# A change to a kernel

A Trainium2 kernel in raw Bass. Each change is traced through the code before it is run; then its result is given, and at the end why.

## The inputs

From the reference program:

~~~python
D_MODEL = 1024
BATCH = 1
SEQ = 256
DEPTH = 2
DEC_BATCH = 8
DEC_SEQ = 8
PAST_LEN = 2048
PAGE_SIZE = 128
D_MIX = D_MODEL
D_A = D_MIX // 2
N_A = 64
H_A = D_A // N_A
D_B = D_MIX - D_A
H_B = 4
DK_B = D_B // H_B
R_W = 64
R_A = 64
R_G = 128
RWKV_COLS = 3 * D_A + R_W + R_A + R_G
MLSTM_COLS = 4 * D_B + 2 * H_B
IN_COLS = RWKV_COLS + MLSTM_COLS
RWKV_SPLITS = [D_A, 2 * D_A, 3 * D_A, 3 * D_A + R_W, 3 * D_A + R_W + R_A]
MLSTM_SPLITS = [2 * D_B, 3 * D_B, 4 * D_B, 4 * D_B + H_B]
CONV_W = 4
CHUNK = 64
D_FF = 2816
ALPHA = (2.0 * DEPTH) ** 0.25
BETA = (8.0 * DEPTH) ** -0.25
LN_EPS = 1e-5
GN_EPS = 64e-5
MH_EPS = 1e-6
kernel_name = 'hymba_rwkv7_mlstm_macaron_deepnorm_step'
~~~

The reference program's inputs, by name, type and shape:

~~~text
x_prompt: float32 [1, 256, 1024]
x_sample: float32 [8, 8, 1024]
state_shift: float32 [2, 8, 1792]
state_wkv: float32 [2, 8, 8, 64, 64]
state_conv: float32 [2, 8, 3, 1024]
state_C: float32 [2, 8, 4, 128, 128]
state_n: float32 [2, 8, 4, 128]
state_m: float32 [2, 8, 4]
ffn1_wg: float32 [2, 1024, 2816]
ffn1_wu: float32 [2, 1024, 2816]
ffn1_wd: float32 [2, 2816, 1024]
ln1_g: float32 [2, 1024]
ln1_b: float32 [2, 1024]
w_in: float32 [2, 1024, 3848]
mu_shift: float32 [2, 1792]
w0: float32 [2, 512]
w2: float32 [2, 64, 512]
a0: float32 [2, 512]
a2: float32 [2, 64, 512]
g2: float32 [2, 128, 512]
k_k: float32 [2, 512]
k_a: float32 [2, 512]
r_k: float32 [2, 8, 64]
gn_g: float32 [2, 512]
gn_b: float32 [2, 512]
conv_w: float32 [2, 4, 1024]
conv_b: float32 [2, 1024]
i_bias: float32 [2, 4]
f_bias: float32 [2, 4]
mh_g: float32 [2, 512]
w_out: float32 [2, 1024, 1024]
ln2_g: float32 [2, 1024]
ln2_b: float32 [2, 1024]
ffn2_wg: float32 [2, 1024, 2816]
ffn2_wu: float32 [2, 1024, 2816]
ffn2_wd: float32 [2, 2816, 1024]
ln3_g: float32 [2, 1024]
ln3_b: float32 [2, 1024]
~~~

## The kernel

This version passes the check below. Parts that the changes do not touch are left out, as marked.

~~~python
import math
from contextlib import ExitStack
import concourse.bass as bass
from concourse import mybir
ALU = mybir.AluOpType
ACT = mybir.ActivationFunctionType
F32 = mybir.dt.float32
F32R = mybir.dt.float32r
AX_X = mybir.AxisListType.X
P = 128
NEG = -1e30
E_HALF = math.exp(-0.5)
class Signal:
    def __init__(self, sem, n, head=0):
        self.sem, self.n, self.head = sem, n, head
    def by(self, L, k):
        return L * self.n + (self.head + k)
def hymba_kernel(nc, I, O):
    DEPTH, DM, FF = I["ffn1_wg"].shape
    TP = I["x_prompt"].shape[1]
    SB, ST, _ = I["x_sample"].shape
    TS = SB * ST
    T = TP + TS
    HA, NA = I["state_wkv"].shape[2:4]
# ... lines 25 to 28 left out
    ALPHA = (2.0 * DEPTH) ** 0.25
# ... lines 30 to 32 left out
    KT = DM // P
    NFF = FF // P
    CH = 64
    NPC = TP // CH
    NCH = NPC + 1
    NJ = DA // P
    NRW = 3 * NJ + 2
    NQK = 2 * DB // P
    NIN = NQK + 2 * HB + NRW
    RCOLS = I["mu_shift"].shape[1]
    GCOL = RCOLS + 4 * DB
    LEAD = CW - 1
    SEG = LEAD + ST
    S0C = LEAD + TP
    W = S0C + SB * SEG
# ... lines 48 to 50 left out
    RS = 4
# ... lines 52 to 54 left out
    WI = U1 + FFN
    WO = WI + NIN
    U2 = WO + KT
    NPOS = U2 + FFN
    LOOK = 3
# ... lines 60 to 66 left out
    with ExitStack() as ctx:
# ... lines 68 to 79 left out
            xl = split.enter_context(nc.sbuf_tensor("xl", [P, KT, T], F32R))
        spare = sb("spare", [P, 2 * KT * T])
        z = sb("z", [P, KT, T])
        ident = sb("ident", [P, P])
# ... lines 84 to 89 left out
        bmask = sb("bmask", [P, SB])
# ... lines 91 to 112 left out
        def area(at, *dims, rows=P, of=scratch):
            n = math.prod(dims)
            assert at + n <= of.shape[1], (at, dims)
            v = of[0:rows, at:at + n]
            if len(dims) == 1:
                return v
            names = " ".join(f"d{i}" for i in range(len(dims)))
            return v.rearrange(f"p ({names}) -> p {names}", **{f"d{i}": d for i, d in enumerate(dims)})
# ... lines 121 to 130 left out
        zflat = z[:, :, :].rearrange("p a b -> p (a b)")
# ... lines 132 to 149 left out
        ar = area(5384, NJ, NCH, 2, CH)
        bk = area(7944, NJ, NCH, 2, CH)
# ... lines 152 to 157 left out
        e2 = area(4 * T, NJ, T, of=zflat)
        pq_wide = area(16584, NQK - 1, W)
        pq_last = area(0, 1, W, of=zflat)
        pq = [pq_wide[:, n, :] for n in range(NQK - 1)] + [pq_last[:, 0, :]]
        NCQ = 3
        cq = [area((1 + i) * W, W, of=zflat) for i in range(NCQ)]
        scores = area(21064, NCH, NJ, 2, 2, CH)
        uv = area(16584, NCH, NJ, 2, CH)
        bkh = area(0, NJ, NCH, 2, CH, of=spare)
# ... lines 167 to 173 stand in the diff
        state = area(9224, 2, NJ, NA)
        sdec = area(9736, NJ, NA)
        rsb = area(9992, NJ, NA)
        ysq = area(10248, NJ, NA)
        rsb_s = area(20168, NJ, NA)
        ctail = area(9224, 2 * DB, rows=LEAD * (SB + 1))
        kt = area(0, NTT, HB, DK, of=ring)
        va = area(1536, NTT, HB, DK + 1, of=ring)
        rexp = area(3084, HB * P, of=ring)
        wexp = area(3596, HB, P, of=ring)
        num = area(4108, NTT, HB, DK + 1, of=ring)
        tail = area(6144, RCOLS, rows=SB + 1, of=ring)
        wkv_rows = area(6144, SB, NJ, NA, of=ring)
# ... lines 187 to 190 left out
        inter = area(27720, 36)
        hsq = area(0, 2 * HB * DK, of=spare)
        vmask = [area(1536, SB, DK, rows=TS, of=spare), area(15304, SB, DK, rows=TS)]
# ... lines 194 to 201 stand in the diff
        pwkv_out = area(7432, NJ, NA)
        ya = area(21064, NJ, T)
        PART = [slice(q * CH, (q + 1) * CH) for q in range(2)]
        bank = [ctx.enter_context(nc.psum_tensor(f"bank{i}", [P, 512], F32)) for i in range(8)]
        raw_in = [signal(f"raw_in{s}", 0) for s in range(RS)]
# ... lines 207 to 295 left out
        NLV = [6] * NPC + [3]
        NSTEP = sum(NLV)
        t1_mm = signal("t1_mm", NSTEP - NCH)
        t1_ready = signal("t1_ready", NSTEP)
        x_mm = signal("x_mm", NSTEP)
        x_copied = signal("x_copied", NSTEP)
# ... lines 302 to 313 left out
        y_ready = signal("y_ready", NPC)
        rs_ready = signal("rs_ready", 1)
        us_ready = signal("us_ready", 2)
        ys_ready = signal("ys_ready", 1)
        s_mm = signal("s_mm", NPC)
        s_ready = signal("s_ready", NPC)
        memory_terms = signal("memory_terms", NJ)
# ... lines 321 to 328 left out
        yb_hi = signal("yb_hi", 1)
        yb_split = signal("yb_split", 1)
# ... lines 331 to 349 left out
        def bcast(ap, dim, n):
            sh = list(ap.shape)
            sh[dim] = n
            return ap.broadcast_to(sh)
# ... lines 354 to 361 left out
        def heads4(b, at=0):
# ... lines 363 to 507 left out
        TAIL, VALUES, KEYS, RVS, ENDS, MEMS = 0, 4, 4 + NCH, 4 + 3 * NCH, 7 + 3 * NCH, 9 + 3 * NCH
        NSIDE = MEMS + SB // 2
        RV = ((0, 1), (2, 3), (NPC,))
        def side(pe, L, k):
# ... lines 512 to 516 left out
            if k < VALUES:
                for i, n in enumerate(range(4 * k, min(4 * k + 4, NRW))):
                    last = pe.transpose(b[0:SB + 1, i * P:(i + 1) * P], tails[:, n, :], ident[:, :])
            elif k < KEYS:
                c = k - VALUES
                for j in range(NJ):
                    for q, part in enumerate(PART):
                        last = pe.matmul(b[PART[1 - q], j * CH:(j + 1) * CH],
                                         rm[part, 2 * NJ + j, c * CH:(c + 1) * CH], ident[part, part],
                                         start=True, stop=True)
            elif k < RVS:
# ... lines 528 to 530 left out
                for j in range(NJ):
                    for kind in range(2):
                        last = pe.matmul(b[PART[q ^ kind], j * NA:(j + 1) * NA], bkh[PART[q], j, c, kind, :],
                                         ident[PART[q], PART[q]], start=True, stop=True)
# ... lines 535 to 543 stand in the diff
                    last = pe.transpose(b[0:LEAD * (SB + 1), i * P:(i + 1) * P],
                                        ends[:, 4 * (k - ENDS) + i, :, :].rearrange("p s j -> p (s j)"), ident[:, :])
            else:
                if k == MEMS:
                    pe.wait_ge(wkv_in.sem, wkv_in.by(L, 16))
                for i in range(2):
                    for j in range(NJ):
                        for part in PART:
                            at = (i * NJ + j) * NA
                            last = pe.matmul(b[part, at:at + NA], wkv_rows[part, 2 * (k - MEMS) + i, j, :],
# ... lines 554 to 590 stand in the diff
                pe.wait_ge(ab_ready.sem, ab_ready.by(L, 1))
            if c < 2:
                pe.wait_ge(out_ready.sem, out_ready.by(L, NIN - NRW - 2 + 2 * c))
            else:
                pe.wait_ge(score_ready.sem, score_ready.by(L, 2 * c - 2))
            for j in range(NJ):
                for q, part in enumerate(PART):
                    for kind in range(2):
                        mm = pe.matmul(bank[score_bank(c) + q][PART[q ^ kind], j * P:(j + 1) * P],
                                       bk[part, j, c, kind, :], ar[part, j, c, :, :].rearrange("p s t -> p (s t)"),
# ... lines 601 to 605 left out
        def own_part_of_y(pe, out, c):
            for j in range(NJ):
                for q, part in enumerate(PART):
                    last = pe.matmul(out[part, j * NA:(j + 1) * NA], scores[:, c, j, q, 1, :], uv[:, c, j, q, :],
                                     start=(j == 0), stop=False, skip_group_check=True)
            return last
        def samples_memory_products(pe, L):
            pe.wait_ge(side_copied.sem, side_copied.by(L, NSIDE))
            sums = bank[3][:, :].rearrange("p (j s t) -> p j s t", j=NJ, s=2)
            for j in range(NJ):
                for b in range(SB):
                    for q, part in enumerate(PART):
                        last = pe.matmul(sums[part, j, :, b * ST:(b + 1) * ST], s0[part, b, j, :],
                                         ar[part, j, NPC, :, b * ST:(b + 1) * ST], start=True, stop=True)
            last.then_inc(samples_mm.sem, 1)
# ... lines 621 to 635 stand in the diff
            pe.wait_ge(us_ready.sem, us_ready.by(L, 2))
            own_part_of_y(pe, bank[3], NPC)
            for j in range(NJ):
                for part in PART:
                    last = pe.matmul(bank[3][part, j * NA:(j + 1) * NA], s0sum[part, j, 1, :], ident[part, part],
                                     start=False, stop=True, skip_group_check=True)
            last.then_inc(samples_mm.sem, 1)
        def samples_memory_after(pe, L, j):
            if j == 0:
                pe.wait_ge(left_done.sem, left_done.by(L, NLEFT))
            pe.wait_ge(memory_terms.sem, memory_terms.by(L, j + 1))
            for q, part in enumerate(PART):
                pe.matmul(bank[4 + j][part, :], uv[:, NPC, j, q, :], bktm[j][q], start=True, stop=False,
                          skip_group_check=True)
            for b in range(SB):
                for q, part in enumerate(PART):
                    last = pe.matmul(bank[4 + j][part, b * NA:(b + 1) * NA], s0[part, b, j, :],
                                     decay[part, b, j, :], start=False, stop=(b == SB - 1), skip_group_check=True)
            last.then_inc(ss_mm.sem, 1)
        def recurrence(pe, L):
            for c in range(NPC):
                if c == 0:
                    pe.wait_ge(x_copied.sem, x_copied.by(L, NSTEP))
                    pe.wait_ge(side_copied.sem, side_copied.by(L, ENDS))
                    rhs = yr[:, slot(0), :, :]
# ... lines 661 to 668 stand in the diff
                        samples_memory_products(pe, L)
                    if c == 2:
                        samples_u(pe, L)
                    if c == 3:
                        samples_memory_after(pe, L, 0)
# ... lines 674 to 681 stand in the diff
                    side(pe, L, NSIDE - 1)
                    left_over(pe, L, NLEFT - 2)
                if c == 1:
# ... lines 685 to 691 left out
                for j in range(NJ):
                    for q, part in enumerate(PART):
                        last = pe.matmul(bank[0][part, (NJ + j) * NA:(NJ + j + 1) * NA], bkt[c][:, j, q, :],
                                         uv[:, c, j, q, :], start=True, stop=True)
                last.then_inc(s_mm.sem, 1)
                if c:
                    pe.wait_ge(y_ready.sem, y_ready.by(L, c))
                last = own_part_of_y(pe, bank[2], c)
                if c:
                    for j in range(NJ):
                        for part in PART:
                            last = pe.matmul(bank[2][part, j * NA:(j + 1) * NA], ar[part, j, c, 1, :],
# ... lines 704 to 707 left out
            pe.wait_ge(y_ready.sem, y_ready.by(L, NPC))
# ... lines 709 to 722 left out
        def tensor_mixers(pe, L):
# ... lines 724 to 735 left out
            pe.wait_ge(score_ready.sem, score_ready.by(L, 2 * NCH))
# ... lines 737 to 823 left out
        def copy_gate_columns(act, L):
            act.wait_ge(cols_turned.sem, cols_turned.by(L, 1))
            act.activation(n0[:, :, :], bank[4][:, 64:64 + SB * HB].rearrange("p (b h) -> p b h", b=SB), ACT.Copy)
            for n in range(NTT):
                rows = TT[n][1]
                src = bank[4][0:rows, n * 3 * HB:(n + 1) * 3 * HB].rearrange("p (q h) -> p q h", q=3)
# ... lines 830 to 839 left out
        def copy_values(act, L, n):
            rows = TT[n][1]
            act.wait_ge(kv_turned.sem, kv_turned.by(L, NTT + n + 1))
            act.activation(va[0:rows, n, :, 0:DK], bank[(7, 4, 5)[n]][0:rows, :].rearrange("p (h d) -> p h d", h=HB),
                           ACT.Copy).then_inc(kv_ready.sem, 1)
# ... lines 845 to 857 left out
        def copy_nums(act, L, n):
# ... lines 859 to 862 left out
            act.activation(num[0:rows, n, 3, :], bank[5][0:rows, 0:DK + 1], ACT.Copy).then_inc(num_ready.sem, 1)
# ... lines 864 to 869 left out
        def copy_side(act, L, k):
            act.wait_ge(side_mm.sem, side_mm.by(L, k + 1))
            b = bank[7]
            if k < VALUES:
                n = min(512, RCOLS - k * 512)
                last = act.activation(tail[:, k * 512:k * 512 + n], b[0:SB + 1, 0:n], ACT.Copy)
            elif k < KEYS:
                for q in range(2):
                    rows = PART[1 - q]
                    last = act.activation(uv[rows, k - VALUES, :, q, :], heads4(b)[rows], ACT.Copy)
            elif k < RVS:
                c, q = (k - KEYS) // 2, (k - KEYS) % 2
                last = act.activation(bkt[c][:, :, q, :], heads4(b), ACT.Copy)
            elif k < ENDS:
                chunks_ = RV[k - RVS]
                last = act.activation(yr[:, slot(chunks_[0]):slot(chunks_[-1]) + 1, :, :].rearrange(
                    "p c j v -> p (c j v)"), b[:, 0:len(chunks_) * NJ * NA], ACT.Copy)
            elif k < MEMS:
                i = k - ENDS
                last = act.activation(ctail[:, i * 512:(i + 1) * 512], b[0:LEAD * (SB + 1), :], ACT.Copy)
            else:
                i = k - MEMS
                last = act.activation(s0[:, 2 * i:2 * i + 2, :, :].rearrange("p b j v -> p (b j v)"), b[:, :],
                                      ACT.Copy)
            last.then_inc(side_copied.sem, 1)
# ... lines 895 to 903 stand in the diff
                    act.wait_ge(samples_mm.sem, samples_mm.by(L, 1))
                    act.activation(s0sum[:, :, :, :].rearrange("p j s t -> p (j s t)"), bank[3][:, :],
                                   ACT.Copy).then_inc(s0sum_ready.sem, 1)
                act.wait_ge(u_mm.sem, u_mm.by(L, c + 1))
                act.activation(uv[PART[1], c, :, 1, :], heads4(bank[1])[PART[1]], ACT.Copy).then_inc(u_ready.sem, 1)
                if c == 0:
                    copy_side(act, L, NSIDE - 1)
                if c == 2:
                    act.wait_ge(samples_mm.sem, samples_mm.by(L, 3))
                    act.activation(uv[PART[1], NPC, :, 1, :], heads4(bank[3])[PART[1]],
                                   ACT.Copy).then_inc(us_ready.sem, 1)
                act.wait_ge(y_mm.sem, y_mm.by(L, c + 1))
                act.activation(yr[:, slot(c), :, :], heads4(bank[2]), ACT.Copy).then_inc(y_ready.sem, 1)
                if c == 2:
                    act.wait_ge(samples_mm.sem, samples_mm.by(L, 4))
                    act.activation(yr[:, slot(NPC), :, :], heads4(bank[3]), ACT.Copy).then_inc(ys_ready.sem, 1)
                    act.wait_ge(left_done.sem, left_done.by(L, NLEFT))
                    act.activation(xh[:, NJ:KT, :], og[:, :, :], ACT.Copy).then_inc(yb_hi.sem, 1)
                    for n in range(LOOK):
                        split_hi(WO + n)
            for part in range(2):
                cols_ = slice(0, NPC * NJ) if part == 0 else slice(NPC * NJ, NCH * NJ)
                act.wait_ge(gvar_ready.sem, gvar_ready.by(L, part + 1))
                act.activation(gnst[:, 1, cols_], gnst[:, 1, cols_], ACT.Sqrt).then_inc(gsd_ready.sem, 1)
            for j in range(NJ):
                act.wait_ge(ss_mm.sem, ss_mm.by(L, j + 1))
                act.activation(wkv_out[:, :, j, :], bank[4 + j][:, :].rearrange("p (b k) -> p b k", b=SB),
                               ACT.Copy).then_inc(sw_ready.sem, 1)
            act.wait_ge(ss_mm.sem, ss_mm.by(L, NJ + 1))
            act.activation(pwkv_out[:, :, :], heads4(bank[4]), ACT.Copy).then_inc(sw_ready.sem, 1)
            for j in range(NJ):
                act.wait_ge(ya_ready.sem, ya_ready.by(L, j + 1))
                act.activation(xh[:, j, :], ya[:, j, :], ACT.Copy).then_inc(ya_hi.sem, 1)
# ... lines 937 to 964 left out
        def level_mask(lv):
            return bcast(lvmask[:, lv, :].rearrange("p (o t) -> p o t", o=1), 1, NJ)
# ... lines 967 to 989 left out
        def gate_sums(dve, L):
            tt, stt, ts = dve.tensor_tensor, dve.scalar_tensor_tensor, dve.tensor_scalar
# ... lines 992 to 1083 left out
        def conv(dve, L, n):
# ... lines 1085 to 1088 left out
            for j in range(CW):
                w = vec[:, V_CW + j * NQK + n:V_CW + j * NQK + n + 1]
                src = pq[n][:, j:j + W - LEAD]
# ... lines 1092 to 1105 left out
        def own_queries(dve, L, h):
            if h >= 2:
                dve.wait_ge(qm_used.sem, qm_used.by(L, h - 1))
            own = qm[h % 2].rearrange("p (b s) -> p b s", b=SB)[:, :, 0:ST]
# ... lines 1110 to 1150 left out
        def head_means(dve, L, g):
            rows, tiles, n, stat, heads, wide = head_views(g)
            tt, stt, ts = dve.tensor_tensor, dve.scalar_tensor_tensor, dve.tensor_scalar
# ... lines 1154 to 1168 left out
        def head_spreads(dve, L, g):
            rows, tiles, n, stat, heads, wide = head_views(g)
            tt, stt = dve.tensor_tensor, dve.scalar_tensor_tensor
# ... lines 1172 to 1224 left out
        def head_spread(dve, i):
            y = yr[:, i, :, :]
            mu, var_ = (gnst[:, k, i * NJ:(i + 1) * NJ] for k in range(2))
            dve.tensor_reduce(mu, y, AX_X, ALU.add)
            dve.drain()
            dve.tensor_scalar(mu, mu, 1.0 / NA, None, ALU.mult)
            dve.drain()
            dve.tensor_tensor(y, y, bcast(mu.rearrange("p (n o) -> p n o", o=1), 2, NA), ALU.subtract)
            dve.drain()
            dve.tensor_tensor(ysq[:, :, :], y, y, ALU.mult)
            dve.drain()
            dve.tensor_reduce(var_, ysq[:, :, :], AX_X, ALU.add)
            dve.drain()
            return dve.tensor_scalar(var_, var_, 1.0 / NA, GN_EPS, ALU.mult, ALU.add)
        def vector_recurrence(dve, L, split_lo):
            tt, stt = dve.tensor_tensor, dve.scalar_tensor_tensor
            for c in range(NPC):
                if c:
                    dve.wait_ge(r_mm.sem, r_mm.by(L, c))
                    tt(rsb[:, :, :], heads4(bank[0]), yr[:, slot(c), :, :], ALU.add).then_inc(r_ready.sem, 1)
                dve.wait_ge(u_mm.sem, u_mm.by(L, c + 1))
                dve.tensor_copy(uv[PART[0], c, :, 0, :], heads4(bank[1])[PART[0]]).then_inc(u_ready.sem, 1)
# ... lines 1247 to 1252 stand in the diff
                    last = dve.tensor_copy(state[:, 1, :, :], heads4(bank[0], 1))
                else:
                    last = tt(state[:, (c + 1) % 2, :, :], sdec[:, :, :], heads4(bank[0], 1), ALU.add)
                last.then_inc(s_ready.sem, 1)
                if c + 1 < NPC:
                    dve.drain()
                    tt(sdec[:, :, :], state[:, (c + 1) % 2, :, :],
                       bcast(dlast[:, :, c + 1:c + 2], 2, NA), ALU.mult)
# ... lines 1261 to 1264 left out
                if c == 1:
                    left_over_done(dve, L, NLEFT - 1)
                    dve.wait_ge(y_ready.sem, y_ready.by(L, 1))
                    head_spread(dve, slot(0))
# ... lines 1269 to 1287 stand in the diff
                dve.reciprocal(sd, sd)
# ... lines 1289 to 1294 stand in the diff
            for j in range(NJ):
                dve.drain()
                stt(out=ya[:, j, :], in0=ya[:, j, :], scalar=col(V_GB, j), in1=gg[:, j, :], op0=ALU.add,
# ... lines 1298 to 1304 left out
        def vector_mixers(dve, L, split_lo):
            tt = dve.tensor_tensor
            for c in range(NCH + 1):
                if c < NCH:
                    tri = scmask[:, 0 if c < NPC else 1, :, :].rearrange("p (o s) t -> p o (s t)", o=1)
                    for q in range(2):
                        dve.wait_ge(score_mm.sem, score_mm.by(L, 2 * c + q + 1))
                        tt(scores[:, c, :, q, :, :].rearrange("p j s t -> p j (s t)"),
                           bank[score_bank(c) + q][:, :].rearrange("p (j s) -> p j s", j=NJ), bcast(tri, 1, NJ),
                           ALU.mult).then_inc(score_ready.sem, 1)
                if c == 0:
                    dve.memset(va[:, :, :, DK:DK + 1], 1.0)
# ... lines 1317 to 1323 stand in the diff
                    tile_logs(dve, L, LOGS_AT.index(n))
                dve.wait_ge(t1_mm.sem, t1_mm.by(L, n - NCH + 1))
                tt(t1[:, c, :, :], heads4(bank[n % 2]), level_mask(lv), ALU.mult).then_inc(t1_ready.sem, 1)
                if n in PRODUCTS_AT:
                    tile_products(dve, L, PRODUCTS_AT.index(n))
                if n in ADDED_AT:
                    memory_added(dve, L, ADDED_AT.index(n))
                if n in QUERIES_AT:
                    own_queries(dve, L, 2 + QUERIES_AT.index(n))
                if n == INTER_AT:
                    inter_sums(dve, L)
                if n in MEANS_AT:
                    head_means(dve, L, MEANS_AT.index(n))
                if n in SPREADS_AT:
                    head_spreads(dve, L, SPREADS_AT.index(n))
# ... lines 1339 to 1343 left out
            vector_recurrence(dve, L, split_lo)
# ... lines 1345 to 1432 left out
        def start_layer(pool, L):
            at = 0
            lay = lambda w: w[bass.ds(L, 1)]
            for name, n in (("mu_shift", NRW), ("w0", NJ), ("a0", NJ), ("k_k", NJ), ("k_a", NJ), ("r_k", NJ),
                            ("gn_g", NJ), ("gn_b", NJ), ("mh_g", NJ), ("conv_b", NQK), ("conv_w", CW * NQK)):
                w = lay(I[name])
                if name == "r_k":
                    src = w.rearrange("l (j h) n -> (l j) (h n)", h=2)
                elif name == "conv_w":
                    src = w.rearrange("l c (n p) -> (l c n) p", p=P)
                else:
                    src = w.rearrange("l (n p) -> (l n) p", p=P)
                pool.dma_start(vrow1[at:at + n, :], src).then_inc(vrows_in.sem, 16)
                at += n
            assert at == NV1
            for i, name in enumerate(("ln1_g", "ln1_b", "ln2_g", "ln2_b", "ln3_g", "ln3_b")):
# ... lines 1449 to 1454 left out
        def load_small_weights(pool, L):
# ... lines 1456 to 1459 left out
            for q, at in enumerate((0, 32)):
                src = lay(I["w_in"])[:, :, GCOL + q * HB:GCOL + (q + 1) * HB].rearrange(
                    "l (k p) n -> p (l k) n", p=P)
                dma(gatew[:, :, at:at + HB], src).then_inc(gatew_in.sem, 16)
            for q, name in enumerate(("i_bias", "f_bias")):
# ... lines 1465 to 1468 left out
        def masked_values(pool, L, h):
            values = va[0:TS, 2, h, 0:DK].rearrange("t (o e) -> t o e", o=1)
            own = bmask[0:TS, :].rearrange("t (b o) -> t b o", o=1)
# ... lines 1472 to 1484 stand in the diff
            dma = pool.dma_start
            carry(pool)
            dma(lim[:, 8:8 + SB], lay(I["state_m"]).rearrange("l b h -> h (l b)"),
                allow_slow_non_contiguous=True).then_inc(m_in.sem, 16)
# ... lines 1489 to 1495 left out
            for c in range(NCH):
                pool.wait_ge(score_ready.sem, score_ready.by(L, 2 * c + 2))
                for q, part in enumerate(PART):
                    one = bcast(id64[part, :].rearrange("p (o t) -> p o t", o=1), 1, NJ)
                    last = pool.tensor_tensor(ati[part, c, :, :], scores[part, c, :, q, 0, :], one, ALU.add)
# ... lines 1501 to 1504 left out
            pool.tensor_tensor(two(bkh[:, :, 0:NPC, :, :]), two(bk[:, :, 0:NPC, :, :]),
                               bcast(dlast[:, :, 0:NPC].rearrange("p j (c o) -> p j c o", o=1), 3, 2 * CH), ALU.mult)
            for s in range(2):
                last = pool.tensor_tensor(
                    seqs(bkh[:, :, NPC, s, :]), seqs(bk[:, :, NPC, s, :]),
                    bcast(dlast[:, :, NPC:NPC + SB].rearrange("p j (c o) -> p j c o", o=1), 3, ST), ALU.mult)
# ... lines 1511 to 1537 left out
            pool.wait_ge(x_copied.sem, x_copied.by(L, NSTEP))
# ... lines 1539 to 1569 left out
        WO_BANKS = (5, 6, 7, 4)
        GROUP = (4, KT - 1, 4)
        @block.sync
        def _(sp):
# ... lines 1574 to 1577 left out
            for L in range(DEPTH):
                def load(p, i, src):
                    slot = slot_of(L, p)
# ... lines 1581 to 1583 left out
                    sp.dma_start(dst, src).then_inc(raw_in[slot].sem, 16)
                def columns(w, col, n=P):
                    return w[bass.ds(L, 1), :, bass.ds(col, n)].rearrange("l (k p) n -> p (l k) n", p=P)
                def ffn(base, wg, wu, wd):
                    def up(p, i):
                        d = p - base
                        src = columns(wg if d % 2 == 0 else wu, (i * (RS // 2) + d // 2) * P)
# ... lines 1591 to 1594 left out
                    for half in range(2):
                        first = base + NUP + half * NDN
                        def down(p, i):
                            src = wd[bass.ds(L, 1), bass.ds((i * RS + (p - first)) * 2 * P, 2 * P),
# ... lines 1599 to 1605 left out
                sp.wait_ge(lo_ready.sem, lo_ready.by(L, WO))
# ... lines 1607 to 1618 left out
                for h in range(HB):
                    sp.wait_ge(left_done.sem, left_done.by(L, LEFT.index(("C", 2 * h + 1)) + 1))
# ... lines 1621 to 1637 left out
        def _(pe):
# ... lines 1639 to 1646 left out
            for L in range(DEPTH):
# ... lines 1648 to 1659 left out
                def first_chunks(base, which, outs):
# ... lines 1661 to 1663 left out
                    for k in range(KT + 1):
                        if k < KT:
                            pe.wait_ge(xh_ready.sem, xh_ready.by(L, before + k + 1))
                            for n in range(LOOK):
                                slot = slot_of(L, base + n)
# ... lines 1669 to 1678 left out
                def first_mixes():
# ... lines 1680 to 1682 left out
                    for n in range(LOOK):
                        pe.wait_ge(lo_ready.sem, lo_ready.by(L, WO + n + 1))
# ... lines 1685 to 1704 left out
                def ffn(base, f, which):
# ... lines 1706 to 1719 left out
                    if f == 0:
                        pe.wait_ge(vrows_in.sem, vrows_in.by(L, 16 * 17))
                        pe.transpose(bank[7][:, 0:NV1], vrow1[0:NV1, :], ident[0:NV1, 0:NV1])
                        pe.transpose(bank[7][:, NV1:NV1 + NV2], vrow2[0:NV2, :],
                                     ident[0:NV2, 0:NV2]).then_inc(vec_turned.sem, 1)
# ... lines 1725 to 1766 left out
                first_chunks(WI, 1, [bank[n][:, 0:T] for n in range(LOOK)])
                for t in range(LOOK, NIN):
# ... lines 1769 to 1774 left out
                    if t == 9:
                        gate_product(pe, L)
                    if t == 12:
# ... lines 1778 to 1784 stand in the diff
                first_mixes()
                for p in range(WO + LOOK, WO + KT):
                    if p == WO + 3:
                        pe.wait_ge(sw_ready.sem, sw_ready.by(L, NJ + 1))
                    if p - WO >= 4:
                        pe.wait_ge(z_ready.sem, z_ready.by(L, KT + p - WO - 3))
                    chunk_of_columns(p, 0, bank[WO_BANKS[(p - WO) % 4]][:, 0:T])
# ... lines 1792 to 1795 left out
            for n, (at, rows) in enumerate(TT):
                for half in range(2):
                    for k in range(4):
                        last = pe.transpose(bank[2 * n + half][0:rows, k * P:(k + 1) * P],
                                            x[:, 4 * half + k, at:at + rows], ident[:, :])
                    last.then_inc(end_turned.sem, 1)
        @block.scalar
        def _(act):
            act.wait_ge(ident_ready.sem, 1)
            act.activation(early, ident[0:1, 0:1], ACT.Copy)
            for L in range(DEPTH):
                def split_hi(p, i=0):
                    slot = slot_of(L, p)
                    act.wait_ge(raw_in[slot].sem, 16 * (i + (L * NPOS + p) // RS + 1))
                    if L or p >= RS:
                        act.wait_ge(used.sem, used.by(L, RS * i + p - RS + 1))
                    act.activation(whi[:, slot, :], raw[:, slot, :], ACT.Copy).then_inc(hi_ready.sem, 1)
                def squares(first, last, which):
                    for o in range(first, last):
                        act.wait_ge(z_ready.sem, z_ready.by(L, which * KT + o + 1))
                        act.activation(sq[:, o, :], z[:, o, :], ACT.Square).then_inc(sq_ready.sem, 1)
# ... lines 1817 to 1834 left out
                def ffn(base, f, which, follow):
# ... lines 1836 to 1847 left out
                    if f == 0:
                        act.wait_ge(vec_turned.sem, vec_turned.by(L, 1))
                        act.activation(vec[:, :], bank[7][:, 0:NV1 + NV2], ACT.Copy).then_inc(vec_ready.sem, 1)
# ... lines 1851 to 1857 left out
                if L == 0:
                    for k in range(KT):
                        act.wait_ge(x0_ready.sem, k + 1)
                        act.activation(xh[:, k, :], x[:, k, :], ACT.Copy).then_inc(x0_hi.sem, 1)
# ... lines 1862 to 1865 left out
                for t in range(NIN):
                    if t + LOOK < NIN:
                        split_hi(WI + t + LOOK)
# ... lines 1869 to 1889 left out
                    if t == 10:
                        first_exponents(act, L)
                    if t == 14:
# ... lines 1893 to 1904 stand in the diff
                act.wait_ge(end_turned.sem, 2 * n + 2)
                act.activation(xrows[0:rows, n, 4 * P:8 * P], bank[2 * n + 1][0:rows, :], ACT.Copy).then_inc(
                    end_high.sem, 1)
        @block.vector
        def _(dve):
# ... lines 1910 to 1914 left out
            for L in range(DEPTH):
                def split_lo(p, i=0):
                    slot = slot_of(L, p)
                    dve.wait_ge(hi_ready.sem, hi_ready.by(L, RS * i + p + 1))
                    dve.tensor_tensor(wlo[:, slot, :], raw[:, slot, :], whi[:, slot, :].bitcast(F32),
                                      ALU.subtract).then_inc(lo_ready.sem, 1)
                def residual(first, last, which, c, b0, done):
                    dve.wait_ge(xf_ready.sem, xf_ready.by(L, which * KT))
                    for o in range(first, last):
                        dve.wait_ge(used.sem, used.by(L, done(o)))
                        dve.scalar_tensor_tensor(out=z[:, o, :], in0=bank[b0 + (o - first) % 4][:, 0:T], scalar=c,
                                                 in1=x[:, o, :], op0=ALU.mult, op1=ALU.add).then_inc(
                            z_ready.sem, 1)
                def layer_norm(which):
                    eps = LN_EPS / ALPHA ** 2
# ... lines 1930 to 1996 left out
                for t in range(NIN):
# ... lines 1998 to 2026 left out
                    if t == 20:
                        bonus_terms(dve, L)
# ... lines 2029 to 2037 stand in the diff
                dve.wait_ge(end_turned.sem, 2 * n + 1)
                dve.tensor_copy(xrows[0:rows, n, 0:4 * P], bank[2 * n][0:rows, :]).then_inc(end_low.sem, 1)
        @block.gpsimd
        def _(pool):
# ... lines 2042 to 2046 left out
            for L in range(DEPTH):
# ... lines 2048 to 2058 left out
                def group_sums(which):
                    for o in range(1, GROUP[which]):
                        for done, out, src in ((z_ready, zsum, z), (sq_ready, sqsum, sq)):
# ... lines 2062 to 2102 left out
~~~

## The check

Each version is built for the chip and then run in the instruction-level simulator with its race detector on. The run must end, and the outputs must be finite and agree with the reference within bounds. A version can fail by a data race, a semaphore race, a deadlock, NaN or inf, wrong values, a read of memory that it has not written, or a refusal by the build. The simulator fills memory that was never written with NaN and refuses most reads of bytes that still belong to an earlier tile. The race detector takes semaphore waits and drains, with what follows from them, as order. Queue order serves between TensorE's matmuls and transposes, except in the row-tile case below; on another engine it does not order a compute instruction's write after an earlier compute instruction's read, whatever the distance. It also counts as data races, when nothing orders them, two engines on one PSUM bank and 32-partition quadrant, reads included; two matmuls from different row tiles of one tiling mode into one bank and quadrant; and two Pool instructions in which different Q7 cores both read or both write the same 16 partitions, the cores being counted from each operand's start partition. A wait on an engine's compute instruction covers its earlier compute instructions. Most reads of SBUF or PSUM bytes last written under another tensor's name are refused, padding included.

## Change 1, to the kernel above

~~~diff
--- before.py
+++ after.py
@@ -167,7 +167,10 @@
         ati = area(2560, NCH, NJ, CH, of=spare)
         t1 = area(2560 + NCH * NJ * CH, NCH, NJ, CH, of=spare)
         xx = zflat.rearrange("p (c x j n) -> p c x j n", c=NCH, x=2, j=NJ)
-        xi, xti = xx[:, :, 0, :, :], xx[:, :, 1, :, :]
+        def xi(q, c, j):
+            return xx[PART[q], c, q, j, :]
+        def xti(q, c, j):
+            return xx[PART[1 - q], c, q, j, :]
         bkt = [area(at, NJ, 2, NA) for at in (26184, 26696, 19144, 19656, 27208)]
         yr = area(7944, NCH, NJ, NA)
         slot = lambda c: (c + 1) % NCH
@@ -194,8 +197,7 @@
         s0 = area(12744, SB, NJ, NA)
         s0sum = area(14792, NJ, 2, TS)
         decay = area(10504, SB, NJ, NA)
-        gaps = zflat.rearrange("p (c x r) -> p c x r", c=NCH, x=2)[:, 0:SB // 2, 0, :]
-        bktm_out = [area(2560, SB, P, of=spare), gaps.rearrange("p c (b n) -> p c b n", b=2),
+        bktm_out = [area(2560, SB, P, of=spare), area(2560 + NCH * NJ * CH, SB, P, of=spare),
                     area(0, SB, P, of=spare), area(15304, SB, P)]
         bktm = [[t[..., q * NA:(q + 1) * NA] for q in range(2)] for t in bktm_out]
         wkv_out = area(5384, SB, NJ, NA)
@@ -535,9 +537,9 @@
             elif k < ENDS:
                 for n, c in enumerate(RV[k - RVS]):
                     for j in range(NJ):
-                        for q, part in enumerate(PART):
+                        for q in range(2):
                             at = (n * NJ + j) * NA
-                            last = pe.matmul(b[part, at:at + NA], scores[PART[1 - q], c, j, q, 0, :],
+                            last = pe.matmul(b[PART[1 - q], at:at + NA], scores[PART[1 - q], c, j, q, 0, :],
                                              uv[PART[1 - q], c, j, q, :], start=True, stop=True)
             elif k < MEMS:
                 for i in range(4):
@@ -554,37 +556,41 @@
                                              ident[part, part], start=True, stop=True)
             last.then_inc(side_mm.sem, 1)
         LEVELS = [(lv, c) for lv in range(6) for c in range(NCH) if lv < NLV[c]]
+        def growth_bank(n):
+            return 2 * ((n + 1) % 2) if n < NCH else 2
         def first_growth(pe, L, c):
             pe.wait_ge(t1_ready.sem, t1_ready.by(L, c + 1))
             if c >= 2:
                 pe.wait_ge(x_copied.sem, x_copied.by(L, c - 1))
             for j in range(NJ):
-                for part in PART:
-                    last = pe.matmul(bank[2 + c % 2][part, j * CH:(j + 1) * CH], xti[part, c, j, :],
-                                     ident[part, part], start=True, stop=True)
+                for q, part in enumerate(PART):
+                    pe.matmul(bank[growth_bank(c) + q][part, j * CH:(j + 1) * CH], t1[part, c, j, :], ident[part, part],
+                              start=True, stop=True)
+                for q, part in enumerate(PART):
+                    last = pe.matmul(bank[growth_bank(c) + q][PART[1 - q], j * CH:(j + 1) * CH], ident[part, part],
+                                     t1[part, c, j, :], start=True, stop=True)
             last.then_inc(x_mm.sem, 1)
         def product(pe, L, n):
             lv, c = LEVELS[n]
-            pe.wait_ge(x_copied.sem, x_copied.by(L, LEVELS.index((lv - 1, c)) + 1))
+            pe.wait_ge(x_copied.sem, x_copied.by(L, max(LEVELS.index((lv - 1, c)) + 1, NCH - 1)))
             pe.wait_ge(t1_ready.sem, t1_ready.by(L, n - 1))
             for j in range(NJ):
-                for part in PART:
-                    last = pe.matmul(bank[n % 2][part, j * CH:(j + 1) * CH], ati[part, c, j, :], xi[part, c, j, :],
+                for q, part in enumerate(PART):
+                    last = pe.matmul(bank[n % 2][PART[1 - q], j * CH:(j + 1) * CH], ati[part, c, j, :], xi(q, c, j),
                                      start=True, stop=True)
             last.then_inc(t1_mm.sem, 1)
         def grow(pe, L, n):
             lv, c = LEVELS[n]
             pe.wait_ge(t1_ready.sem, t1_ready.by(L, n + 1))
-            pe.wait_ge(x_copied.sem, x_copied.by(L, n - 1))
-            if lv < NLV[c] - 1:
-                for j in range(NJ):
-                    for part in PART:
-                        pe.matmul(bank[2 + n % 2][part, j * CH:(j + 1) * CH], xti[part, c, j, :], t1[part, c, j, :],
+            pe.wait_ge(x_copied.sem, x_copied.by(L, n))
+            for j in range(NJ):
+                if lv < NLV[c] - 1:
+                    for q in range(2):
+                        pe.matmul(bank[2 + q][PART[q], j * CH:(j + 1) * CH], xti(q, c, j), t1[PART[1 - q], c, j, :],
                                   start=True, stop=True)
-            for j in range(NJ):
-                for part in PART:
-                    last = pe.matmul(bank[2 + n % 2][part, (NJ + j) * CH:(NJ + j + 1) * CH], t1[part, c, j, :],
-                                     xti[part, c, j, :], start=True, stop=True)
+                for q in range(2):
+                    last = pe.matmul(bank[2 + q][PART[1 - q], j * CH:(j + 1) * CH], t1[PART[1 - q], c, j, :],
+                                     xti(q, c, j), start=True, stop=True)
             last.then_inc(x_mm.sem, 1)
         def scores_of_chunk(pe, L, c):
             if c == 0:
@@ -621,15 +627,15 @@
         def samples_r(pe, L):
             pe.wait_ge(s0sum_ready.sem, s0sum_ready.by(L, 1))
             for j in range(NJ):
-                for part in PART:
-                    last = pe.matmul(bank[3][part, j * NA:(j + 1) * NA], s0sum[part, j, 0, :], ident[part, part],
-                                     start=True, stop=True)
+                for q, part in enumerate(PART):
+                    last = pe.matmul(bank[3][PART[1 - q], j * NA:(j + 1) * NA], s0sum[part, j, 0, :],
+                                     ident[part, part], start=True, stop=True)
             last.then_inc(samples_mm.sem, 1)
         def samples_u(pe, L):
             pe.wait_ge(rs_ready.sem, rs_ready.by(L, 1))
             for j in range(NJ):
-                for part in PART:
-                    last = pe.matmul(bank[3][part, j * NA:(j + 1) * NA], xti[part, NPC, j, :], rsb_s[part, j, :],
+                for q, part in enumerate(PART):
+                    last = pe.matmul(bank[3][part, j * NA:(j + 1) * NA], xti(q, NPC, j), rsb_s[PART[1 - q], j, :],
                                      start=True, stop=True)
             last.then_inc(samples_mm.sem, 1)
         def samples_y(pe, L):
@@ -661,8 +667,8 @@
                 else:
                     pe.wait_ge(s_ready.sem, s_ready.by(L, c))
                     for j in range(NJ):
-                        for part in PART:
-                            last = pe.matmul(bank[0][part, j * NA:(j + 1) * NA], ar[part, j, c, 0, :],
+                        for q, part in enumerate(PART):
+                            last = pe.matmul(bank[0][PART[1 - q], j * NA:(j + 1) * NA], ar[part, j, c, 0, :],
                                              state[part, c % 2, j, :], start=True, stop=True)
                     last.then_inc(r_mm.sem, 1)
                     if c == 1:
@@ -674,8 +680,8 @@
                     pe.wait_ge(r_ready.sem, r_ready.by(L, c))
                     rhs = rsb[:, :, :]
                 for j in range(NJ):
-                    for part in PART:
-                        last = pe.matmul(bank[1][part, j * NA:(j + 1) * NA], xti[part, c, j, :], rhs[part, j, :],
+                    for q, part in enumerate(PART):
+                        last = pe.matmul(bank[1][part, j * NA:(j + 1) * NA], xti(q, c, j), rhs[PART[1 - q], j, :],
                                          start=True, stop=True)
                 last.then_inc(u_mm.sem, 1)
                 if c == 0:
@@ -895,9 +901,11 @@
         def copy_growth(act, L, n):
             lv, c = LEVELS[n]
             act.wait_ge(x_mm.sem, x_mm.by(L, n + 1))
-            lo, hi = int(lv == NLV[c] - 1), 1 + int(lv > 0)
-            act.activation(xx[:, c, lo:hi, :, :].rearrange("p x j s -> p (x j s)"),
-                           bank[2 + n % 2][:, lo * NJ * CH:hi * NJ * CH], ACT.Copy).then_inc(x_copied.sem, 1)
+            for q in range(2):
+                rows = slice(0, P) if lv < NLV[c] - 1 else PART[1 - q]
+                last = act.activation(xx[rows, c, q, :, :].rearrange("p j s -> p (j s)"),
+                                      bank[growth_bank(n) + q][rows, 0:NJ * CH], ACT.Copy)
+            last.then_inc(x_copied.sem, 1)
         def scalar_recurrence(act, L, split_hi):
             for c in range(NPC):
                 if c == 1:
@@ -1247,6 +1255,11 @@
                 if c == 2:
                     dve.wait_ge(samples_mm.sem, samples_mm.by(L, 3))
                     dve.tensor_copy(uv[PART[0], NPC, :, 0, :], heads4(bank[3])[PART[0]]).then_inc(us_ready.sem, 1)
+                    dve.wait_ge(y_ready.sem, y_ready.by(L, 2))
+                    head_spread(dve, slot(1))
+                if c == 3:
+                    dve.wait_ge(ys_ready.sem, ys_ready.by(L, 1))
+                    head_spread(dve, slot(NPC))
                 dve.wait_ge(s_mm.sem, s_mm.by(L, c + 1))
                 if c == 0:
                     dve.wait_ge(ends_left.sem, ends_left.by(L, 32))
@@ -1269,19 +1282,13 @@
                     dve.wait_ge(samples_mm.sem, samples_mm.by(L, 2))
                     tt(rsb_s[:, :, :], heads4(bank[3]), yr[:, slot(NPC), :, :], ALU.add).then_inc(rs_ready.sem, 1)
                 if c == 2:
-                    dve.wait_ge(y_ready.sem, y_ready.by(L, 2))
-                    head_spread(dve, slot(1))
                     dve.wait_ge(yb_hi.sem, yb_hi.by(L, 1))
                     tt(xl[:, NJ:KT, :], og[:, :, :], xh[:, NJ:KT, :].bitcast(F32), ALU.subtract).then_inc(
                         yb_split.sem, 1)
-            dve.wait_ge(ys_ready.sem, ys_ready.by(L, 1))
-            head_spread(dve, slot(NPC))
             dve.wait_ge(y_ready.sem, y_ready.by(L, 3))
             head_spread(dve, slot(2)).then_inc(gvar_ready.sem, 1)
             dve.wait_ge(y_ready.sem, y_ready.by(L, NPC))
             head_spread(dve, slot(3)).then_inc(gvar_ready.sem, 1)
-            for n in range(LOOK):
-                split_lo(WO + n)
             for part, (first, n) in enumerate(((0, NPC), (NPC, 1))):
                 dve.wait_ge(gsd_ready.sem, gsd_ready.by(L, part + 1))
                 sd = gnst[:, 1, first * NJ:(first + n) * NJ]
@@ -1289,6 +1296,8 @@
                 dve.drain()
                 ys = yr[:, first:first + n, :, :].rearrange("p c j v -> p (c j) v")
                 tt(ys, ys, bcast(sd.rearrange("p (n o) -> p n o", o=1), 2, NA), ALU.mult).then_inc(yn_ready.sem, 1)
+            for n in range(LOOK):
+                split_lo(WO + n)
             dve.wait_ge(y_back.sem, y_back.by(L, 1))
             stt(out=ya[:, 0, :], in0=bank[0][:, 0:T], scalar=col(V_GG, 0), in1=bonus[:, 0, :], op0=ALU.mult,
                 op1=ALU.add)
@@ -1317,7 +1326,7 @@
                     dve.wait_ge(qk_ready.sem, qk_ready.by(L, NQK))
                 if c:
                     dve.wait_ge(ati_ready.sem, ati_ready.by(L, c))
-                    tt(xti[:, c - 1, :, :], ati[:, c - 1, :, :], level_mask(0), ALU.mult).then_inc(t1_ready.sem, 1)
+                    tt(t1[:, c - 1, :, :], ati[:, c - 1, :, :], level_mask(0), ALU.mult).then_inc(t1_ready.sem, 1)
             for n in range(NCH, NSTEP):
                 lv, c = LEVELS[n]
                 if n in LOGS_AT:
@@ -1472,13 +1481,8 @@
             pool.tensor_tensor(vmask[h % 2], bcast(values, 1, SB), bcast(own, 2, DK),
                                ALU.mult).then_inc(vmask_ready.sem, 1)
         def memory_term(pool, L, j):
-            if j == 1:
-                own = bcast(bmask[:, 0:SB].rearrange("p (c b o) -> p c b o", b=2, o=1), 3, P)
-                src = bkt[NPC][:, j, :, :].rearrange("p (o u q) n -> p o u (q n)", o=1, u=1)
-                src = bcast(bcast(src, 1, SB // 2), 2, 2)
-            else:
-                own = bcast(bmask[:, :].rearrange("p (b o) -> p b o", o=1), 2, P)
-                src = bcast(bkt[NPC][:, j, :, :].rearrange("p (o q) n -> p o (q n)", o=1), 1, SB)
+            own = bcast(bmask[:, :].rearrange("p (b o) -> p b o", o=1), 2, P)
+            src = bcast(bkt[NPC][:, j, :, :].rearrange("p (o q) n -> p o (q n)", o=1), 1, SB)
             pool.tensor_tensor(bktm_out[j], src, own, ALU.mult).then_inc(memory_terms.sem, 1)
         def pool_mixers(pool, L):
             lay = lambda w: w[bass.ds(L, 1)]
@@ -1778,7 +1782,7 @@
                         key_norms(pe, L)
                     if t == 15:
                         bonus_sums(pe, L)
-                    if t == 22:
+                    if t == 24:
                         gate_columns(pe, L)
                     in_tile(t)
                 tensor_mixers(pe, L)
@@ -1893,12 +1897,16 @@
                         logarithms(act, L)
                     if t == 17:
                         second_exponents(act, L)
-                    if t == 22:
+                    if t == 24:
                         copy_gate_columns(act, L)
                 scalar_mixers(act, L, split_hi)
-                for p in range(WO, WO + KT):
-                    split_hi(p + LOOK)
-                    squares(p - WO, p - WO + 1, 1)
+                split_hi(WO + LOOK)
+                split_hi(WO + LOOK + 1)
+                squares(0, LOOK, 1)
+                split_hi(WO + LOOK + 2)
+                for p in range(LOOK, KT):
+                    split_hi(WO + p + LOOK)
+                    squares(p, p + 1, 1)
                 layer_norm(1)
                 ffn(U2, 1, 2, range(NPOS, NPOS + LOOK) if L + 1 < DEPTH else [])
             for n, (_, rows) in enumerate(TT):
@@ -2029,9 +2037,16 @@
                     if 20 <= t < 20 + NQK:
                         conv(dve, L, t - 20)
                 vector_mixers(dve, L, split_lo)
-                for p in range(WO, WO + KT):
-                    split_lo(p + LOOK)
-                    residual(p - WO, p - WO + 1, 1, 1.0 / ALPHA, WO_BANKS[(p - WO) % 4], lambda o: WO + o + 1)
+                def mixed(p):
+                    residual(p, p + 1, 1, 1.0 / ALPHA, WO_BANKS[p % 4], lambda o: WO + o + 1)
+                split_lo(WO + LOOK)
+                for p in range(LOOK):
+                    mixed(p)
+                split_lo(WO + LOOK + 1)
+                split_lo(WO + LOOK + 2)
+                for p in range(LOOK, KT):
+                    mixed(p)
+                    split_lo(WO + p + LOOK)
                 layer_norm(1)
                 ffn(U2, 1, 2, range(NPOS, NPOS + LOOK) if L + 1 < DEPTH else [])
             for n, (_, rows) in enumerate(TT):
~~~

### Trace

1. Hunks in order.
- `xi`, `xti` become functions: `xi(q)` on `PART[q]`, `xti(q)` on `PART[1-q]` of `xx[c, q, j]`, in `zflat`.
- `bktm_out[1]` moves from gaps in `zflat` to `spare` at 3840.
- `side` RVS writes bank 7 on `PART[1-q]`.
- `growth_bank`, `first_growth`, `product` and `grow` get new banks 0 to 3, row tiles and `x_copied` waits.
- `samples_r`, `samples_u` and the r and u products of `recurrence` change halves (banks 3, 0, 1).
- `copy_growth` makes two copies with one increment.
- `head_spread(slot(1))` and `head_spread(slot(NPC))` move earlier; `split_lo(WO+n)` moves later.
- The first DVE write goes to `t1` instead of `xti`.
- `memory_term` loses its special case for j=1.
- The gate columns move from t=22 to t=24, on PE and ACT.
- The WO loops of ACT and DVE are reordered.

2. Sizes: NPC=4, NCH=5, NJ=4, T=320. `xx` takes 5·2·4·64=2560 floats, exactly `zflat`. `t1` takes `spare` 3840..5120 of 5120. `bktm_out[1]` takes 3840..4864. All are in bounds.

3. Algebra. Formerly `xti` was the masked `ati` and `xi` its transpose. Now `first_growth` computes `t1ᵀ·I` on `PART[q]` (`xi`) and `Iᵀ·t1` on `PART[1-q]` (`xti`). `product` gives `atiᵀ·xi` with rows on `PART[1-q]`, so later `t1` blocks sit on the other half. `grow` reads `t1[PART[1-q]]` with `xti(q)`, also on `PART[1-q]`, giving `xtiᵀ·t1` on `PART[q]` and `t1ᵀ·xti` on `PART[1-q]`: the former formulas. `lvmask` has the same pattern on both halves, so the exchange of halves needs no new mask. Values agree.

4. Do row tiles meet in one bank and quadrant? In `first_growth`, bank `g+q` receives only row tile q. In `grow`, bank `2+q` receives only row tile 1-q. In `product`, row tile q goes to `PART[1-q]`, so quadrants are disjoint. First growth n=4 put row tile 0 in bank 2 and grow n=5 puts row tile 1 there; `x_copied.by(L, n)` = 5 waits for ACT's copy of n=4, which followed `x_mm`. That closes it.

5. Bank reuse in first growth: n=0,2,4 use 2/3 and n=1,3 use 0/1. For c=2 the wait is `x_copied` 1 (n=0), c=3 waits 2 (n=1), c=4 waits 3 (n=2). Product n=5 writes bank 1, read by ACT for n=1 and n=3: `max(1, NCH - 1)` = 4 covers n=3. Product n=6 in bank 0: max(2,4)=4. Product n=7 reuses bank 1 after `t1_ready` 6, whose sixth increment is DVE's read for n=5. Last, n=26 is (5,3): the wait is index 22+1=23 for its own X. Grow 26 waits `x_copied` 26, the copy of 25. Closed for these banks.

6. Are the scores gone from banks 0 and 1 when n=1 writes them? `tensor_mixers` holds `score_ready.by(L, 2 * NCH)`, all ten score reads. Its place relative to the first call of `first_growth` is left out, as is `score_bank`. The order of `product` calls relative to `first_growth(3)` is left out too, so a cycle through the new wait of 4 is not shown; nothing printed shows one.

7. `copy_growth`: below the last level all rows of both banks were written by `first_growth` or `grow`. At the last level only `PART[1-q]` is written and only `PART[1-q]` copied. No unwritten PSUM is read. The increment hangs on the second copy, and a wait covers the earlier one.

8. `t1` lifetime. First write follows `ati_ready`. The next write for the same c, at n=5, waits `t1_mm` 1; that product follows `first_growth` on PE, so its reads of `t1` are covered. A later write follows a product which waited `x_copied` for (lv-1,c), after `grow` read the block. Another tenant of `spare` 3840..5120 at the earlier time is not printed. `xx` is now written by ACT only, after `x_mm` ← `t1_ready` ← DVE; the DVE loop waits `qk_ready` NQK before its first `t1`, so `cq` and `pq_last` are finished.

9. `bktm_out[1]` over `t1`: the last reader of `t1` is grow 26, covered by the Pool's `x_copied.by(L, NSTEP)`. The calls after that wait are left out, but slot 0 lies over `ati` already, and j=1 formerly lay in `xx`. The general branch gives output, source and mask all `[P, 8, 128]`; it served j=0, 2, 3. Later reuse by the WO residual's squares waits `z_ready`, from `used`, after all memory matmuls on PE.

10. Recurrence halves. RVS puts head q of `yr` on `PART[1-q]`; r goes to bank 0 `PART[1-q]`; `rsb` adds like to like. u uses `xti(q)` and `rhs[PART[1-q]]`, both on one half, writing bank 1 `PART[q]`, where ACT and DVE read head q. For c=0 `rhs` is `yr[:, slot(0)]`, also on `PART[1-q]`. Samples do the same through `s0sum`, bank 3 and `rsb_s`. Row tiles map one to one to halves each time. Bank 3 passes from row q→q to row q→1-q after `s0sum_ready`, and on to `samples_u` after `rs_ready`. Bank 0's r for c waits `s_ready` c. `yr` after y is on the normal halves, written whole by ACT after the DVE sum. Consistent.

11. `head_spread` moves. At c=2 DVE waits `y_ready` 2: y of c=1 needs only u of c=1 and `y_ready` 1, no later DVE work. At c=3 it waits `ys_ready` 1: `samples_y` needs `us_ready` 2, and DVE gave its part at c=2. ACT copies ys before its own u copy of c=3, without which PE cannot issue s of c=3; so DVE adds no cycle by waiting before `s_mm` 4. Is `sdec`, written at c=2, still ordered before the read at c=3, now that the spread at the end of c=2 is gone? The new spread at c=3 contains drains before that read. `ysq` at 10248..10504 abuts `decay` at 10504, without overlap, and each spread drains before rewriting `ysq`. `gvar_ready` 1 follows slots 0 to 3 of `gnst`, count 2 follows slot 4: as `cols_` needs.

12. WO order. `split_lo(WO+0..2)` needs hi splits made by ACT at c=2, and comes before `y_back`; PE needs `lo_ready` only in `first_mixes`. ACT then splits WO+3 (used WO) and WO+4 (used WO+1); DVE takes WO+3, then residuals 0..2, which need used WO+3 from `first_mixes`. Squares 0..2 follow, then hi WO+5, then DVE lo WO+4 and WO+5. Tile 3 needs lo WO+3, tile 4 lo WO+4 and `z_ready` KT+1: met. Middle p=4: residual 4 needs tile 4, present; lo WO+7 needs hi WO+7, which waits used WO+4. Last p=7: tile 7 needs lo WO+7, made at p=4; hi WO+10 waits used WO+7. Index sets 3..10 are unchanged, so counts hold.

13. Gate columns at 24: PE and ACT move together and `cols_turned` still precedes the copy. DVE's consumer and any use of bank 4 by tiles 22 and 23 are left out. No printed wait between t=22 and t=24 needs `n0` or the columns.

14. Weighing: the riskiest new access is the product in banks 0/1 after first growth, closed by `max(..., NCH - 1)`; next is `bktm_out[1]` over `t1`, closed by `x_copied` NSTEP. No printed line yields a fault. What remains open are unseen tenants of `spare`, the call order in `tensor_mixers` and bank 4 near t=24. The forecast is a pass, a race being the likeliest alternative.

Verdict before the run: it passes the check (chance of passing: 77 in 100).

### Result

The version failed with a data race.

~~~text
RaceCondition: Single-core race (core 0)
WRITE(xl) without proper synchronization with prior op WRITE(spare) which is Pool instruction #195, but this WRITE is only synchronized with Pool instructions through #193.
Prior Instruction I-14407 :  PL TensorTensor out=[dt.float32@spare_set+3840:[[5120, 128], [1, 1024]]] in=[dt.float32@scratch_set+27336:[[27840, 128], [0, 8], [1, 128]], dt.float32@bmask_set:[[8, 128], [1, 8], [0, 128]]] op=AluOpType.mult  update:S[memory_terms]++1
Current Instruction I-12578 : DVE TensorTensor wait:S[yb_hi]>=1 out=[dt.float32r@xl_set+1280:[[2560, 128], [1, 1280]]] in=[dt.float32@scratch_set:[[27840, 128], [1, 1280]], dt.float32@xh_set+1280:[[2560, 128], [1, 1280]]] op=AluOpType.subtract  update:S[yb_split]++1
~~~

## Trying a fix

The detector sets Pool's write of `spare` at 3840, 1024 floats, against the DVE's write of `xl[:, NJ:KT]` at 1280, 1280 floats. The first is `memory_term` with j=1, since change 1 moved `bktm_out[1]` to `2560 + NCH * NJ * CH` = 3840. The names share bytes: the message and the sizes fit `xl` lying likely at `spare` 2560, so `xl` 1280..2560 is `spare` 3840..5120. Slots 0 and 2 touch only low halves, written after the memory products. The high half is written at c=2 after `yb_hi` alone, whereas `samples_memory_after(1)` still has to read the slot. The DVE knows Pool through #193, the term is #195. The moved slot set this off. The repair must hold the `xl` write until that read is done, `ss_mm` 2. Pool waiting instead would let the late split spoil the terms. `xx` has no gap left, as both its halves hold live `xti` blocks.

~~~diff
--- before.py
+++ after.py
@@ -1282,8 +1282,4 @@
                     dve.wait_ge(samples_mm.sem, samples_mm.by(L, 2))
                     tt(rsb_s[:, :, :], heads4(bank[3]), yr[:, slot(NPC), :, :], ALU.add).then_inc(rs_ready.sem, 1)
-                if c == 2:
-                    dve.wait_ge(yb_hi.sem, yb_hi.by(L, 1))
-                    tt(xl[:, NJ:KT, :], og[:, :, :], xh[:, NJ:KT, :].bitcast(F32), ALU.subtract).then_inc(
-                        yb_split.sem, 1)
             dve.wait_ge(y_ready.sem, y_ready.by(L, 3))
             head_spread(dve, slot(2)).then_inc(gvar_ready.sem, 1)
@@ -1299,4 +1295,8 @@
             for n in range(LOOK):
                 split_lo(WO + n)
+            dve.wait_ge(yb_hi.sem, yb_hi.by(L, 1))
+            dve.wait_ge(ss_mm.sem, ss_mm.by(L, 2))
+            tt(xl[:, NJ:KT, :], og[:, :, :], xh[:, NJ:KT, :].bitcast(F32), ALU.subtract).then_inc(
+                yb_split.sem, 1)
             dve.wait_ge(y_back.sem, y_back.by(L, 1))
             stt(out=ya[:, 0, :], in0=bank[0][:, 0:T], scalar=col(V_GG, 0), in1=bonus[:, 0, :], op0=ALU.mult,
~~~

`ss_mm` 2 covers PE's reads of slot 1, and through `memory_terms` Pool's write, so the pair is ordered; `yb_split` still rises once a layer. The new risk is a cycle if a left-out line makes PE wait for `yb_split` before the j=1 memory product, or a reuse of `og` that leaned on the old place. Bank 5 serves that product before the first WO tile, so a cycle is unlikely. A hidden second fault remains possible. Chance of passing: 77 in 100.

The patched version passed the check.

The run confirms that waiting for `ss_mm` 2 orders the pair, with no deadlock; the patched version was not run on a chip. The patch cures the fault, giving up the split's early place beside the recurrence. The try guessed at where PE waits for `yb_split` and where it makes the j=1 memory product, as both places are left out. "would let the late split spoil the terms" is false: if Pool waited for `yb_split`, the term would overwrite the split's result in `xl`.

## Why change 1 failed

Bytes that two tensor names share need an order from the last reader of the earlier contents to the next writer, as well as between the writers. The Trainium skill's overview calls unsynced concurrent access to the same memory a real hazard. Before the change the j=1 term lay in `zflat`, off `xl`. A chip would be harmed (not run): the term overwrites the split's result in `xl`, or is overwritten before `samples_memory_after` reads it, should the writes fall so.

The trace in hindsight. Step 9 went wrong. It asked what preceded the new `bktm_out[1]` in `t1`, then closed the later side with "Later reuse by the WO residual's squares waits `z_ready`". No printed line places those squares in `spare`, and the real later writer, the DVE's split of `og` into `xl` at `c == 2`, was never tested.

Step 8 left open another tenant of the range "at the earlier time". The allocation of `xl` on `split`, directly before a `spare` of twice its size, is printed, and it was not looked at for the later time either. Step 14 then counted the new area as closed by `x_copied` NSTEP, which covers the readers of `t1` and says nothing about `xl`.

Step 9 also leaned on slot 0, which lies over `ati`. Slots 0 and 2, at 2560 to 3584 and 0 to 1024, stay off the halves written at `c == 2`, with `xh` likely in the first half of `spare`, so that comparison did not carry over to slot 1. The patched version keeps the slot and moves the later write behind its reader.

To carry over. When a change moves a buffer inside a shared area, find every tensor whose bytes the area overlays, including tensors of a nested allocation scope, and check that the new write is ordered after the uses of what lay there before, and that each later write to those bytes is ordered after the new writer and its readers.
